# A change to a kernel

A Trainium2 kernel in raw Bass. Each change is traced through the code before it is run; then its result is given, and at the end why.

## The inputs

From the reference program:

~~~python
D_MODEL = 1024
BATCH = 1
SEQ = 512
DEPTH = 2
DEC_BATCH = 8
DEC_SEQ = 8
PAST_LEN = 4096
PAGE_SIZE = 128
N_MIXERS = 2
N_LAYERS_A = (DEPTH + 1) // 2
N_LAYERS_B = DEPTH // 2
PLE_DIM = 256
CONV_W = 4
D_RNN = 1536
N_BLOCKS_A = 6
BLOCK_A = D_RNN // N_BLOCKS_A
LRU_C = 8.0
INNER_M = 2 * D_MODEL
N_HEADS_M = 4
HEAD_DIM_M = INNER_M // N_HEADS_M
QKV_BLOCK = 4
N_QKV_BLOCKS = INNER_M // QKV_BLOCK
CHUNK_M = 64
D_FF = ((8 * D_MODEL + 3 * 256 - 1) // (3 * 256)) * 256
EPS = 1e-6
kernel_name = "hybrid_rglru_mlstm_decoder_step"
~~~

The reference program's inputs, by name, type and shape:

~~~text
x_prompt: float32 [1, 512, 1024]
x_sample: float32 [8, 8, 1024]
state_rglru_conv: float32 [1, 8, 3, 1536]
state_rglru_h: float32 [1, 8, 1536]
state_mlstm_conv: float32 [1, 8, 3, 2048]
state_mlstm_C: float32 [1, 8, 4, 512, 512]
state_mlstm_n: float32 [1, 8, 4, 512]
state_mlstm_m: float32 [1, 8, 4]
p_prompt: float32 [2, 1, 512, 256]
p_sample: float32 [2, 8, 8, 256]
norm_mix: float32 [2, 1024]
norm_ffn: float32 [2, 1024]
norm_final: float32 [1024]
rg_w_in: float32 [1, 1024, 3072]
rg_conv_w: float32 [1, 4, 1536]
rg_conv_b: float32 [1, 1536]
rg_w_r: float32 [1, 6, 256, 256]
rg_b_r: float32 [1, 1536]
rg_w_i: float32 [1, 6, 256, 256]
rg_b_i: float32 [1, 1536]
rg_lambda: float32 [1, 1536]
rg_w_out: float32 [1, 1536, 1024]
ml_w_in: float32 [1, 1024, 4096]
ml_conv_w: float32 [1, 4, 2048]
ml_conv_b: float32 [1, 2048]
ml_w_q: float32 [1, 512, 4, 4]
ml_w_k: float32 [1, 512, 4, 4]
ml_w_v: float32 [1, 512, 4, 4]
ml_w_gates: float32 [1, 6144, 8]
ml_b_gates: float32 [1, 8]
ml_norm: float32 [1, 2048]
ml_w_out: float32 [1, 2048, 1024]
ffn_w_up: float32 [2, 1024, 5632]
ffn_w_down: float32 [2, 2816, 1024]
ple_w_proj: float32 [2, 256, 1024]
ple_w_gate: float32 [2, 1024, 1024]
ple_b_gate: float32 [2, 1024]
~~~

## The kernel

This version passes the check below. Parts that the changes do not touch are left out, as marked.

~~~python
import itertools
from contextlib import ExitStack, contextmanager
import concourse.bass as bass
from concourse import mybir
F32 = mybir.dt.float32
F32R = mybir.dt.float32r
ALU = mybir.AluOpType
ACT = mybir.ActivationFunctionType
ds = bass.ds
P = 128
D_MODEL, SEQ, DEC_B, DEC_S = 1024, 512, 8, 8
N_STOK = DEC_B * DEC_S
GROUP_T = N_STOK // 2
T = SEQ + N_STOK
HALF_T = T // 2
HALF_TP = SEQ - HALF_T
D_RNN, INNER, D_FF, PLE = 1536, 2048, 2816, 256
CONV_W, TAIL = 4, 3
HEADS, HD = 4, 512
CX, CR, CI, CF = D_MODEL // P, D_RNN // P, INNER // P, D_FF // P
GROUPS = [(0, 8), (8, 8), (16, 6)]
# ... lines 22 to 30 left out
RING = 4
FIRST = 1
UNITS = 8
CSLOTS = 6
HALVES = 2 * UNITS * HEADS
HI_SLOTS, LO_SLOTS, RAW_SLOTS = (0, 1), (2, 3), (4, 5)
# ... lines 37 to 45 stand in the diff
OUT_SLABS = (11, 1, 6, 6)
OUT_AHEAD = (5, 1, 6, 6)
# ... lines 48 to 80 left out
TOKEN_TILES = [(i * P, min(P, T - i * P)) for i in range(-(-T // P))]
class Tally:
    looped = None
    def __init__(self, step=1):
        self.step, self.at, self.k, self.j, self.per = step, 0, 0, None, 0
    def adv(self, n=1):
        if self.j is None:
            assert Tally.looped is None, "a tally that the loop doesn't know"
            self.at += n
        else:
            self.k += n
        return self.now()
    def now(self):
        if self.j is None or not self.per:
            return (self.at + self.k) * self.step
        return self.j * (self.per * self.step) + (self.at + self.k) * self.step
# ... lines 97 to 99 left out
def loop(eng, n, per):
    with eng.Fori(0, n) as j:
        Tally.looped = per
        for t, p in per.items():
            t.j, t.per, t.k = j, p, 0
        yield j
        for t, p in per.items():
            assert t.k == p, (t.k, p)
            t.j, t.k, t.at = None, 0, t.at + p * n
        Tally.looped = None
def hybrid_trunk(nc, I, O):
    ctx = ExitStack()
    with ctx:
        def sb_in(stack, name, shape, dt=F32):
            return stack.enter_context(nc.sbuf_tensor(name, shape, dt))
        def sb(name, shape, dt=F32):
            return sb_in(ctx, name, shape, dt)
        credits = {}
        def sem(name, credit=0):
            s = ctx.enter_context(nc.semaphore(name))
            credits[id(s)] = credit
            return s
# ... lines 122 to 128 left out
        X = sb("X", [P, CX, T])
        RSTD = sb("RSTD", [P, T])
        SQUARE_SUM = sb("SQUARE_SUM", [P, 2, T])
        SQUARES = sb("SQUARES", [P, 2, T])
        IDENT = sb("IDENT", [P, P])
        ONES = sb("ONES", [P, P])
        VECS1 = sb("VECS1", [P, P])
        VECS2 = sb("VECS2", [P, P])
        LAM8 = sb("LAM8", [P, 3, CR])
        EPS_COL = sb("EPS_COL", [P, 1])
        RSTD_COLS = sb("RSTD_COLS", [P, 8])
# ... lines 140 to 158 left out
        def above(stack, name, kb):
            sb_in(stack, name, [P, kb * 256])
# ... lines 161 to 177 left out
        with ExitStack() as p1:
            above(p1, "weights1", 24)
            A_HI, A_LO = sb_in(p1, "A_HI", kb36, F32R), sb_in(p1, "A_LO", kb36, F32R)
            G_HI, G_LO = sb_in(p1, "G_HI", kb36, F32R), sb_in(p1, "G_LO", kb36, F32R)
            B_HI, B_LO = sb_in(p1, "B_HI", kb36, F32R), sb_in(p1, "B_LO", kb36, F32R)
# ... lines 183 to 189 stand in the diff
        with ExitStack() as p0:
            above(p0, "weights0", 24 + 36)
# ... lines 192 to 205 left out
        with ExitStack() as pl:
            above(pl, "weightsl", 24 + 36)
            X_ROWS = sb_in(pl, "X_ROWS", [P, len(TOKEN_TILES), D_MODEL])
            VEC_ROWS = sb_in(pl, "VEC_ROWS", [P, 2, P])
# ... lines 210 to 212 left out
        with ExitStack() as pj:
            above(pj, "weightsj", 24 + 36)
# ... lines 215 to 222 stand in the diff
            XM = XM_XC[:, 0:CI, :]
            XC = XM_XC[:, CI:2 * CI, :]
            with ExitStack() as p2a:
                above(p2a, "inputs2", 36)
# ... lines 227 to 251 left out
        EXP_NEG_M, DEN, SCALE_F = SQUARE_SUM[:, 0, :], SQUARE_SUM[:, 1, :], SQUARES[:, 1, :]
# ... lines 253 to 260 left out
        ps = ctx.enter_context(nc.psum_tensor("ps", [P, 8, 512], F32))
        psv = ps[:, :, :].rearrange("p (s m h) n -> p s m h n", s=2, m=2)
# ... lines 263 to 266 left out
        slab_used = sem("slab_used", 2 * RING)
        psum_freed = [sem("psum0_freed"), sem("psum1_freed")]
        misc_done = sem("misc_done", FIRST)
# ... lines 270 to 274 left out
        x_ready = sem("x_ready")
        xn_hi = sem("xn_hi")
        xn_ready = sem("xn_ready")
        sq_ready = sem("sq_ready")
        acc_ready = sem("acc_ready")
        acc_clear = sem("acc_clear")
        std_ready = sem("std_ready")
# ... lines 282 to 285 left out
        gelu_done, s_ready, a_ready = sem("gelu_done"), sem("s_ready"), sem("a_ready")
        v_in, v_ready, scan_done = sem("v_in"), sem("v_ready"), sem("scan_done", FIRST)
# ... lines 288 to 294 stand in the diff
        rows_ready = sem("rows_ready")
        lo_rows, gate_sel = sem("lo_rows"), sem("gate_sel")
# ... lines 297 to 305 left out
        cp_stored = [sem("cp_stored0"), sem("cp_stored1")]
        c_loaded = [sem(f"c_loaded{i}") for i in range(CSLOTS)]
        c_stored = [sem(f"c_stored{i}", 16 * FIRST) for i in range(CSLOTS)]
# ... lines 309 to 315 stand in the diff
            return t.rearrange("p m (h n) -> p m h n", h=2)
        def psum4(s):
# ... lines 318 to 323 stand in the diff
                    t[:, :, pre + SEQ:pre + SEQ + DEC_B * seg].rearrange("p m (b t) -> p m b t", b=DEC_B)[:, :, :, lead:lead + DEC_S])
        def tight(t):
# ... lines 326 to 330 left out
        def _(sp):
# ... lines 332 to 335 left out
            def slab(src):
                sp.wait_ge(lo_ready, lo_t.adv() - 4 + RING)
# ... lines 338 to 341 left out
            for i, (t0, n) in enumerate(TOKEN_TILES):
                src = I["x_prompt"][0, t0:t0 + n, :] if t0 < SEQ else I["x_sample"].rearrange("b t d -> (b t) d")
# ... lines 344 to 364 left out
            late_rows = [
# ... lines 366 to 368 left out
                (N_IN_ROWS[:, :], r("state_mlstm_n", "l b h (k p) -> (l b h k) p", p=P)),
                (VEC_ROWS[0:64, 1, :], r("ml_conv_w", "l w (c p) -> (l w c) p", p=P)),
# ... lines 371 to 377 stand in the diff
            for s in range(RG_N + 1):
                if s < RG_N:
                    for k in range(4):
                        rg_block_slab(next(n_rg), w_slab(rg_in, k, slice(s * 256 + D_RNN, s * 256 + D_RNN + 256)))
                if s == 0:
                    for dst, src in late_rows:
                        sp.dma_start(dst, src).then_inc(rows_loaded, 16)
# ... lines 385 to 412 left out
            def ple(layer):
                for m in range(4):
                    slab(w_slab(I["ple_w_proj"][layer], 0, slice(m * 256, m * 256 + 256)))
                with loop(sp, 2, {lo_t: 8}) as j:
                    for m in range(2):
                        for k in range(4):
                            slab(w_slab(I["ple_w_gate"][layer], k, ds(j * 512 + m * 256, 256)))
# ... lines 420 to 496 left out
            for g in range(2):
# ... lines 498 to 500 left out
                with loop(sp, 2, {lo_t: 8}) as j:
                    for m in range(2):
# ... lines 503 to 508 stand in the diff
            for dst, src in ((O["rg_conv_s"].rearrange("l b t d -> (l b t) d"), RG_ROWS[0:24, :]),
                             (O["rg_h_s"].rearrange("l b d -> (l b) d"), RG_ROWS[24:32, :]),
# ... lines 511 to 516 left out
                sp.dma_start(dst, src).then_inc(stored, 16)
            with nc.allow_non_contiguous_dma(reason="m, 36 numbers"):
# ... lines 519 to 530 stand in the diff
                sp.wait_ge(cp_stored[half], 16 * HEADS)
        @block.gpsimd
        def _(pool):
            slabs, step, conv_t, sq_t, misc = Tally(), Tally(), Tally(), Tally(), Tally()
            uses = [Tally(), Tally()]
            scans, ys = Tally(), Tally()
            phase = [0]
            def split_lo():
                n = slabs.adv()
                if isinstance(n, int) and n > TOTAL:
                    return
                pool.wait_ge(hi_ready, n)
                s = phase[0] % 4
                phase[0] += 1
                pool.tensor_tensor(W_LO[:, s], W_RAW[:, s], W_HI[:, s].bitcast(F32), ALU.subtract).then_inc(lo_ready, 1)
# ... lines 546 to 632 left out
            def ffn(gh=G_HI, gl=G_LO):
                for g, (g0, gn) in enumerate(GROUPS):
                    with loop(pool, gn // 2, {slabs: 8, ys: 1}) as j:
                        for k in range(8):
                            split_lo()
                        pool.wait_ge(y_hi, ys.adv())
                        g_lo(j, gh, gl, GATED)
                    ks = gn // 2
                    n = 4 if ks % 2 else 2
# ... lines 642 to 664 stand in the diff
            def fold(i):
                g = GATE_W[:, i * CI:i * CI + CI]
                link(pool.tensor_tensor(g, g, QKV_BLOCKS[:, i, 0:CI].unsqueeze(3).broadcast_to([P, CI, 4, 8]), ALU.mult))
            def row_selectors():
# ... lines 669 to 675 left out
                pool.tensor_scalar(LO_ROWS[:, :].unsqueeze(2), LO_BITS[:, :, 0:1], -1.0, None, ALU.mult).then_inc(lo_rows, 1)
# ... lines 677 to 723 left out
            def v_stack(h):
                for g in range(2):
                    t0 = SEQ + g * GROUP_T
# ... lines 727 to 731 left out
            def key_tokens(h):
                bank = at(h, "ks")
                pool.wait_ge(bank_freed[bank], FREED[h, "ks", bank])
                for g in range(2):
                    t0 = SEQ + g * GROUP_T
# ... lines 737 to 765 left out
            for g in range(2):
                with loop(pool, 2, {slabs: 8, ys: 2}) as j:
                    for m in range(2):
                        for k in range(4):
                            split_lo()
                        small_lo(4 * j + 2 * m, B_HI, B_LO)
                if g:
                    next_norm()
                with loop(pool, 2, {slabs: 8}) as j:
                    for m in range(2):
# ... lines 776 to 788 stand in the diff
                act.wait_ge(act_step, step.adv())
            def split_hi():
                n = slabs.adv()
                if isinstance(n, int) and n > TOTAL:
                    return
                s = phase[0] % 4
                phase[0] += 1
                act.wait_ge(raw_loaded[s], raw_t[s].adv())
                stand_alone(act)
                act.wait_ge(slab_used, n - 4 + 2 * RING)
                stand_alone(act)
                act.activation(W_HI[:, s], W_RAW[:, s], ACT.Copy).then_inc(hi_ready, 1)
            def split_per(n):
                return {slabs: n, **{t: n // 4 for t in raw_t}}
            def prep(c0, gain, hi, norm=True):
                act.wait_ge(x_ready, xr.adv())
                stand_alone(act)
                for m in range(2):
                    if gain is None:
                        ins = act.activation(hi[:, ds(c0 + m, 1), :], X[:, ds(c0 + m, 1), :], ACT.Copy)
                    else:
                        ins = act.activation(hi[:, ds(c0 + m, 1), :], X[:, ds(c0 + m, 1), :], ACT.Copy,
                                             scale=VECS1[:, ds(gain + c0 + m, 1)])
                ins.then_inc(xn_hi, 1)
                if norm:
                    before = sq_t.adv() - 1
                    if not is_zero(before):
                        act.wait_ge(acc_ready, before)
                        stand_alone(act)
                    act.activation(SQUARES[:, :, :], X[:, ds(c0, 2), :], ACT.Square).then_inc(sq_ready, 1)
            def std(s):
                uses[s].adv()
                act.wait_ge(misc_done, misc.adv() + FIRST)
                act.activation(RSTD[:, :].rearrange("p (h n) -> p h n", h=2), ps[:, 4 * s:4 * s + 2, 0:HALF_T], ACT.Sqrt,
                               bias=EPS_COL[:, :], scale=1.0 / D_MODEL).then_inc(psum_freed[s], 1)
# ... lines 824 to 959 left out
            def ffn(last_out, gh):
                for g, (g0, gn) in enumerate(GROUPS):
                    with loop(act, gn // 2, {**split_per(8), jobs: 8, uses[0]: 1, uses[1]: 1, blk: 1}) as j:
# ... lines 963 to 974 left out
                        act.activation(gh[:, ds(2 * j, 2), :], GATED[:, :, :], ACT.Copy).then_inc(y_hi, 1)
# ... lines 976 to 978 left out
                    if lastg:
                        act.wait_ge(misc_done, misc.adv() + FIRST)
                        act.activation(P_HI[:, :, 0:SEQ], ps[:, 0:4:2, 0:SEQ], ACT.Copy)
                        act.activation(P_HI[:, :, SEQ:T], ps[:, 1:4:2, 0:N_STOK], ACT.Copy).then_inc(pt_hi, 1)
                        uses[0].adv()
                    with loop(act, 4 // n, {**split_per(ks * n), jobs: ks * n, uses[0]: n // 2, uses[1]: n // 2,
                                            xr: n if lastg else 0}) as j:
                        for m in range(n):
                            for k in range(ks):
                                split_hi()
                            jobs.adv(ks)
# ... lines 990 to 1004 stand in the diff
                        act.wait_ge(slab_used, jobs.adv(4) + 2 * RING)
                        stand_alone(act)
                        s = (m + 1) % 2
                        uses[s].adv()
# ... lines 1009 to 1033 stand in the diff
                act.activation(XM_PAD[:, :, XB0:XB0 + DEC_B * SEG].rearrange("p m (b t) -> p m b t", b=DEC_B)[:, :, :, 0:TAIL],
                               ML_CONV_IN[:, 2 * n:2 * n + 2, :].rearrange("p m (b t) -> p m b t", b=DEC_B), ACT.Copy).then_inc(pads_ready, 1)
            def value(h, i):
                n, bank = TOKEN_TILES[i][1], at(h, f"v{i}")
                act.wait_ge(piece_done, DONE[h, f"v{i}"])
                act.activation(V_ROWS[0:n, i, :], ps[0:n, bank, :], ACT.Copy).then_inc(bank_freed[bank], 1)
# ... lines 1040 to 1221 left out
            for g in range(2):
# ... lines 1223 to 1226 left out
                with loop(act, 2, {**split_per(8), jobs: 8, uses[0]: 1, uses[1]: 1, blk: 2}) as j:
                    for m in range(2):
# ... lines 1229 to 1237 left out
                        act.activation(B_HI[:, ds(4 * j + 2 * m, 2), :], GATED[:, :, :], ACT.Copy).then_inc(y_hi, 1)
                if g:
                    act.wait_ge(acc_clear, 4)
                else:
                    root_mean(HEADS - 1, "hn", SEQ, N_STOK)
                with loop(act, 2, {**split_per(8), jobs: 8, uses[0]: 1, uses[1]: 1,
                                   **({xr: 2, sq_t: 2} if g else {})}) as j:
                    for m in range(2):
                        for k in range(4):
                            split_hi()
                        jobs.adv(4)
                        uses[m].adv()
                        if g:
# ... lines 1251 to 1261 stand in the diff
            uses = [Tally(), Tally()]
            ys = Tally()
            def link(ins):
                ins.then_inc(dve_step, 1)
                dve.wait_ge(dve_step, step.adv())
            def xn_lo(c0, gain, hi, lo):
                dve.wait_ge(xn_hi, hi_t.adv())
                if gain is None:
                    dve.tensor_tensor(lo[:, ds(c0, 2), :], X[:, ds(c0, 2), :], hi[:, ds(c0, 2), :].bitcast(F32),
                                      ALU.subtract).then_inc(xn_ready, 1)
                    return
                for m in range(2):
                    ins = dve.scalar_tensor_tensor(
                        lo[:, ds(c0 + m, 1), :], X[:, ds(c0 + m, 1), :], VECS1[:, ds(gain + c0 + m, 1)],
                        hi[:, ds(c0 + m, 1), :].bitcast(F32), ALU.mult, ALU.subtract)
                ins.then_inc(xn_ready, 1)
# ... lines 1278 to 1301 left out
            cl = [Tally(16), Tally(16)]
            def rstd(s):
# ... lines 1304 to 1311 stand in the diff
                dve.wait_ge(misc_done, misc.adv() + FIRST)
                uses[s].adv()
                dve.tensor_copy(X[:, :, t0:t0 + n],
                                ps[:, 4 * s:4 * s + 2, :].rearrange("p b (c t) -> p (b c) t", t=P)[:, :, 0:n])\
                    .then_inc(psum_freed[s], 1)
# ... lines 1317 to 1321 left out
            dve.wait_ge(misc_done, misc.adv() + FIRST)
            dve.tensor_copy(VECS1[:, :], ps[:, 4, 0:P]).then_inc(psum_freed[1], 1)
            dve.wait_ge(psum_freed[1], uses[1].adv())
            dve.nop().then_inc(vec1_ready, 1)
            dve.wait_ge(psum_freed[0], 3)
            for m in range(4):
                dve.nop().then_inc(x_ready, 1)
            for m in range(4):
                xn_lo(2 * m, G_MIX, A_HI, A_LO)
            dve.wait_ge(rms_ready, 1)
            dve.reciprocal(RSTD_COLS[:, 0:4], RSTD_COLS[:, 0:4])
            link(dve.reciprocal(RSTD_COLS[0:N_STOK, 4:5], RSTD_COLS[0:N_STOK, 4:5]))
            for i, (t0, n) in enumerate(TOKEN_TILES):
# ... lines 1335 to 1341 stand in the diff
                ins = dve.tensor_copy(dst, src)
                ins.then_inc(dve_step, 1)
                step.adv()
            uses[1].adv()
            dve.wait_ge(dve_step, step.now())
            dve.nop().then_inc(vecs_ready, 1)
            dve.nop().then_inc(psum_freed[1], 1)
            dve.wait_ge(misc_done, misc.adv() + FIRST)
            dve.tensor_copy(RSTD[:, 0:SEQ], ps[:, 4, 0:SEQ])
            dve.tensor_copy(RSTD[:, SEQ:T], ps[:, 5, 0:N_STOK]).then_inc(std_ready, 1)
            dve.wait_ge(std_ready, stds.adv())
            dve.nop().then_inc(psum_freed[1], 1)
# ... lines 1354 to 1492 left out
            def ffn(layer, hi, lo):
                for g, (g0, gn) in enumerate(GROUPS):
# ... lines 1495 to 1509 left out
                    last = g == len(GROUPS) - 1
                    if last:
                        dve.wait_ge(misc_done, misc.adv() + FIRST)
                        dve.wait_ge(pt_hi, layer + 1)
                        dve.tensor_tensor(P_LO[:, :, 0:SEQ], ps[:, 0:4:2, 0:SEQ], P_HI[:, :, 0:SEQ].bitcast(F32), ALU.subtract)
                        link(dve.tensor_tensor(P_LO[:, :, SEQ:T], ps[:, 1:4:2, 0:N_STOK], P_HI[:, :, SEQ:T].bitcast(F32), ALU.subtract))
                        dve.nop().then_inc(pt_ready, 1)
                        dve.nop().then_inc(psum_freed[0], 1)
                        uses[0].adv()
                    with loop(dve, 4 // n, {jobs: ks * n, uses[0]: n // 2, uses[1]: n // 2, hi_t: n if last else 0}) as j:
                        for m in range(n):
# ... lines 1521 to 1533 stand in the diff
                        dve.wait_ge(psum_freed[s], uses[s].adv())
# ... lines 1535 to 1554 stand in the diff
                for m in range(2):
                    c0 = 4 * j + 2 * m
                    n = ml.adv()
                    dve.wait_ge(slab_used, jobs.adv(4) + 2 * RING)
# ... lines 1559 to 1562 left out
                    dve.wait_ge(psum_freed[m], uses[m].adv())
# ... lines 1564 to 1787 left out
            for g in range(2):
# ... lines 1789 to 1805 left out
                if g:
                    dve.wait_ge(acc_clear, 4)
                with loop(dve, 2, {jobs: 8, uses[0]: 1, uses[1]: 1, **({hi_t: 2, sq_sum: 2} if g else {})}) as j:
                    for m in range(2):
                        add_to_x(4, m, 4 * j + 2 * m, bool(g))
                        if g:
                            xn_lo(4 * j + 2 * m, G_FFN + 8, A_HI, A_LO)
                            add_squares_of_x()
# ... lines 1814 to 1835 stand in the diff
            uses = [Tally(), Tally()]
            phase = [0]
            def use(s):
                before = uses[s].adv() - 1
                if not is_zero(before):
                    pe.wait_ge(psum_freed[s], before)
            def job(s, pairs, operand, before=None, first=0, last=None, own=False):
                if first == 0:
                    use(s)
                for i in range(first, pairs if last is None else last):
                    if before:
                        before(i)
                    if own:
                        pe.wait_ge(lo_dve, dve_slabs.adv())
                    else:
                        pe.wait_ge(lo_ready, slabs.adv() + RING)
                    w = phase[0] % 4
                    phase[0] += 1
                    for k in range(2):
                        hi, lo = operand(2 * i + k)
                        for m in range(2):
                            wc = slice(m * P, m * P + P)
                            for q, (a, x) in enumerate(((W_HI, hi), (W_HI, lo), (W_LO, hi))):
                                for h in range(2):
                                    ins = pe.matmul(ps[:, 4 * s + 2 * m + h, 0:HALF_T], a[:, w, k, wc], x[:, h * HALF_T:h * HALF_T + HALF_T],
                                                    start=i == 0 and k == 0 and q == 0,
                                                    stop=i == pairs - 1 and k == 1 and q == 2)
                    ins.then_inc(slab_used, 1)
# ... lines 1864 to 1870 left out
            def chunks(hi, lo):
                return lambda k: (hi[:, k, :], lo[:, k, :])
# ... lines 1873 to 1880 left out
            def x_rows(i, s):
                t0, n = TOKEN_TILES[i]
# ... lines 1883 to 1887 left out
                ins.then_inc(misc_done, 1)
# ... lines 1889 to 1895 left out
            pe.transpose(ps[:, 4, 0:P], VEC_ROWS[:, 0, :], IDENT[:, :]).then_inc(misc_done, 1)
            def between(i):
                pe.wait_ge(xn_ready, i + 1)
# ... lines 1899 to 1905 stand in the diff
                    for c in range(CI):
                        ins = pe.transpose(ps[:, 6, c * 24:c * 24 + 24], ML_IN_ROWS[:, c * P:c * P + P], IDENT[0:24, 0:24])
                    ins.then_inc(misc_done, 1)
                if i == 3:
                    use(1)
                    pe.wait_ge(diag_ready, 1)
                    for t0, n in TOKEN_TILES:
                        dst = ps[:, 4, t0:t0 + n] if t0 < SEQ else ps[:, 5, 0:n]
                        ins = pe.matmul(dst, ONES[0:n, :], DIAG[0:n, t0:t0 + n], start=True, stop=True)
                    ins.then_inc(misc_done, 1)
# ... lines 1916 to 1934 left out
            def ffn(layer, hi, lo, gh, gl, acc, xn0):
                for g, (g0, gn) in enumerate(GROUPS):
                    last = g == len(GROUPS) - 1
# ... lines 1938 to 1945 left out
                    if last:
                        turn_in(layer)
                    with loop(pe, 4 // n, {slabs: ks * n, uses[0]: n // 2, uses[1]: n // 2}) as j:
# ... lines 1949 to 1960 stand in the diff
                for c in range(2):
                    for i, (t0, n) in enumerate(TOKEN_TILES):
# ... lines 1963 to 1986 stand in the diff
                for s in range(2):
                    job(s, 4, chunks(B_HI, B_LO))
# ... lines 1989 to 2270 left out
            for g in range(2):
                if g:
                    states()
                if g == 0:
                    for b in range(4):
                        pe.wait_ge(bank_freed[b], max(n for (_, _, at), n in FREED.items() if at == b))
                    job(0, 4, chunks(A_HI, A_LO), lambda i: pe.wait_ge(xn_ready, 16 + i + 1))
# ... lines 2278 to 2282 left out
                else:
                    with loop(pe, 2, {slabs: 8, uses[0]: 1, uses[1]: 1}) as j:
                        for s in range(2):
                            job(s, 4, chunks(A_HI, A_LO))
                with loop(pe, 2, {slabs: 8, uses[0]: 1, uses[1]: 1}) as j:
                    for s in range(2):
# ... lines 2289 to 2297 stand in the diff
         ("rg_conv_s", (1, 8, 3, 1536)), ("rg_h_s", (1, 8, 1536)), ("ml_conv_s", (1, 8, 3, 2048)),
         ("ml_C_s", (1, 8, 4, 512, 512)), ("ml_n_s", (1, 8, 4, 512)), ("ml_m_s", (1, 8, 4))]
# ... lines 2300 to 2305 left out
    arrays, ins, outs = {}, {}, {}
# ... lines 2307 to 2309 left out
        ins[name] = nc.dram_tensor(f"in_{name}_dram", a.shape, _mybir.dt.from_np(a.dtype), kind="ExternalInput").ap()
    for name, shape in _OUTS:
# ... lines 2312 to 2315 left out
~~~

## The check

Each version is built for the chip and then run in the instruction-level simulator with its race detector on. The run must end, and the outputs must be finite and agree with the reference within bounds. A version can fail by a data race, a semaphore race, a deadlock, NaN or inf, wrong values, a read of memory that it has not written, or a refusal by the build. The simulator fills memory that was never written with NaN and refuses most reads of bytes that still belong to an earlier tile. The race detector takes semaphore waits and drains, with what follows from them, as order. Queue order serves between TensorE's matmuls and transposes, except in the row-tile case below; on another engine it does not order a compute instruction's write after an earlier compute instruction's read, whatever the distance. It also counts as data races, when nothing orders them, two engines on one PSUM bank and 32-partition quadrant, reads included; two matmuls from different row tiles of one tiling mode into one bank and quadrant; and two Pool instructions in which different Q7 cores both read or both write the same 16 partitions, the cores being counted from each operand's start partition. A wait on an engine's compute instruction covers its earlier compute instructions. Most reads of SBUF or PSUM bytes last written under another tensor's name are refused, padding included.

## Change 1, to the kernel above

~~~diff
--- before.py
+++ after.py
@@ -37,9 +37,8 @@
 STATES_STORED = [16 * (1 + len(range(slot, HALVES, CSLOTS))) for slot in range(CSLOTS)]
 UNIT_BANKS = (4, 5, 6, 7)
 VECS_LOADED = 16 * 7
-ROWS_LOADED = 16 * 9
+ROWS_LOADED = 16 * 8
 STATE_JOBS = 4
-X_PAIRS_DONE = 6 * CX // 2
 RG_N = 6
 RG_SLABS = 10 * RG_N
 DVE_SLABS = 4 * (RG_N - 1)
@@ -183,7 +182,8 @@
             GATE = sb_in(p1, "GATE", [P, 2, T])
             GATED = sb_in(p1, "GATED", [P, 2, T])
             P_ROWS = sb_in(p1, "P_ROWS", [P, len(TOKEN_TILES), PLE])
-            Y_ROWS = sb_in(p1, "Y_ROWS", [P, 2, D_MODEL])
+            GAIN_ROW = sb_in(p1, "GAIN_ROW", [P, D_MODEL])
+            sb_in(p1, "room1", [P, D_MODEL])
             RG_ROWS = sb_in(p1, "RG_ROWS", [36, D_RNN])
             ML_ROWS = sb_in(p1, "ML_ROWS", [27, INNER])
             N_ROWS = sb_in(p1, "N_ROWS", [P, 2, P])
@@ -215,8 +215,8 @@
             P_PROJ = sb_in(pj, "P_PROJ", [P, CX, T])
         P_HI, P_LO = G_HI[:, CX - 2:CX, :], G_LO[:, CX - 2:CX, :]
         with ExitStack() as pf:
-            above(pf, "weightsf", 24 + 72)
-            X_GAIN = sb_in(pf, "X_GAIN", [P, CX, T])
+            above(pf, "weightsf", 24 + 70)
+            Y_ROWS = sb_in(pf, "Y_ROWS", [P, len(TOKEN_TILES), D_MODEL])
         with ExitStack() as p2:
             above(p2, "weights2", 24)
             XM_XC = sb_in(p2, "XM_XC", [P, 2 * CI, T])
@@ -288,7 +288,9 @@
         y_ready, y_hi, y_lo = sem("y_ready"), sem("y_hi"), sem("y_lo", FIRST)
         silu_done = sem("silu_done")
         p_loaded, pt_hi, pt_ready = sem("p_loaded"), sem("pt_hi"), sem("pt_ready")
-        out_rows, stored, y_stored = sem("out_rows"), sem("stored"), [sem("y_stored0"), sem("y_stored1")]
+        stored, y_stored, y_tile = sem("stored"), sem("y_stored"), [sem(f"y_tile{i}") for i in range(len(TOKEN_TILES))]
+        gain_loaded, turned, gained, tile_sums = sem("gain_loaded"), sem("turned"), sem("gained"), sem("tile_sums")
+        last_gate, total_ready, last_root, last_rstd = sem("last_gate"), sem("total_ready"), sem("last_root"), sem("last_rstd")
         wqkv_loaded, wgr_loaded, et_ready = sem("wqkv_loaded"), sem("wgr_loaded"), sem("et_ready")
         xm_copied, xc_silu = sem("xm_copied"), sem("xc_silu")
         f_ready, ln_ready, t1_ready, er_ready, iws_in = sem("f_ready"), sem("ln_ready"), sem("t1_ready"), sem("er_ready"), sem("iws_in")
@@ -309,7 +311,7 @@
         sd_ready, h_done = sem("sd_ready"), sem("h_done")
         states_out, xf_ready = sem("states_out"), sem("xf_ready")
         G_MIX, G_FFN, C_RCW, C_RCB, C_BR, C_BI, C_LAM = 0, 16, 32, 80, 92, 104, 116
-        C_MCW, C_MCB, C_MN, C_PB, C_NF = 0, 64, 80, 96, 112
+        C_MCW, C_MCB, C_MN, C_PB = 0, 64, 80, 96
         def pair4(t):
             return t.rearrange("p m (h n) -> p (m h) n", h=2)
         def pair5(t):
@@ -318,6 +320,9 @@
             return ps[:, 4 * s:4 * s + 4, 0:HALF_T]
         def gelu_of(s):
             return GELU_T[:, :, :] if s < RG_N - 1 else XB_PAD[:, :, TAIL:TAIL + T]
+        ROW_SUMS = SQUARE_SUM[:, 0, 0:15].rearrange("p (k i) -> p k i", k=3)
+        ROW_TOTAL = SQUARE_SUM[:, 0, 16:21]
+        EARLY = 6 * P
         RB = RSTD[:, :].rearrange("p (h n) -> p h n", h=2).unsqueeze(1).broadcast_to([P, 2, 2, HALF_T])
         def padded(t, width, seg, lead, pre):
             return (t[:, :, pre:pre + SEQ],
@@ -371,7 +376,6 @@
                 (VEC_ROWS[64:80, 1, :], r("ml_conv_b", "l (c p) -> (l c) p", p=P)),
                 (VEC_ROWS[80:96, 1, :], r("ml_norm", "l (c p) -> (l c) p", p=P)),
                 (VEC_ROWS[96:112, 1, :], r("ple_b_gate", "l (c p) -> (l c) p", p=P)),
-                (VEC_ROWS[112:120, 1, :], r("norm_final", "(c p) -> c p", p=P)),
             ]
             assert 16 * len(late_rows) == ROWS_LOADED
             n_rg = itertools.count()
@@ -503,6 +507,9 @@
                         for k in range(4):
                             slab(w_slab(ml_out, 4 * g + k, ds(j * 512 + m * 256, 256)))
             load_p(1, h_done, 2 * HEADS)
+            for half in range(2):
+                sp.wait_ge(cp_stored[half], 16 * HEADS)
+            sp.dma_start(GAIN_ROW[:, :], I["norm_final"].rearrange("(o d) -> o d", o=1).broadcast_to([P, D_MODEL])).then_inc(gain_loaded, 16)
             ffn(1)
             ple(1)
             sp.wait_ge(states_out, 4)
@@ -519,12 +526,11 @@
                 sp.dma_start(O["ml_m_p"].rearrange("l b h -> h (l b)"), M_OUT[:, 0:1]).then_inc(stored, 16)
                 sp.dma_start(O["ml_m_s"].rearrange("l b h -> h (l b)"), M_OUT[:, 1:1 + DEC_B]).then_inc(stored, 16)
             for i, (t0, n) in enumerate(TOKEN_TILES):
-                sp.wait_ge(out_rows, i + 1)
+                sp.wait_ge(y_tile[i], 2)
                 dst = O["y_prompt"][0, t0:t0 + n, :] if t0 < SEQ else O["y_sample"].rearrange("b t d -> (b t) d")
-                sp.dma_start(dst, Y_ROWS[0:n, i % 2, :]).then_inc(y_stored[i % 2], 16)
+                sp.dma_start(dst, Y_ROWS[0:n, i, :]).then_inc(y_stored, 16)
             sp.wait_ge(stored, 16 * 10)
-            sp.wait_ge(y_stored[0], 16 * 3)
-            sp.wait_ge(y_stored[1], 16 * 2)
+            sp.wait_ge(y_stored, 16 * len(TOKEN_TILES))
             for slot in range(CSLOTS):
                 sp.wait_ge(c_stored[slot], 16 * len(range(slot, HALVES, CSLOTS)) + 16 * FIRST)
             for half in range(2):
@@ -642,23 +648,25 @@
                     with loop(pool, 4 // n, {slabs: ks * n}) as j:
                         for k in range(ks * n):
                             split_lo()
-            def ple(last):
+            def ple():
                 for k in range(4):
                     split_lo()
                 misc.adv()
                 next_norm()
-                for j in (range(2) if last else (None,)):
-                    if last:
-                        body(j)
-                    else:
-                        with loop(pool, 2, {slabs: 8}) as j:
-                            body(j)
+                with loop(pool, 2, {slabs: 8}) as j:
+                    body(j)
+            def last_ple():
+                for k in range(4 + 16):
+                    split_lo()
+                pool.wait_ge(gained, 8)
+                pool.wait_ge(last_rstd, 1)
+                pool.tensor_scalar(Y_ROWS[:, 3, 0:EARLY], Y_ROWS[:, 3, 0:EARLY], RSTD_COLS[:, 3:4], None, ALU.mult).then_inc(y_tile[3], 1)
             def body(j):
                 for m in range(2):
                     for k in range(4):
                         split_lo()
             ffn()
-            ple(False)
+            ple()
             def link(ins):
                 ins.then_inc(pool_step, 1)
                 pool.wait_ge(pool_step, step.adv())
@@ -776,13 +784,13 @@
                         for k in range(4):
                             split_lo()
             ffn()
-            ple(True)
+            last_ple()
         @block.scalar
         def _(act):
             slabs, step, sq_t, misc, jobs = Tally(), Tally(), Tally(), Tally(), Tally()
             raw_t = [Tally(16) for _ in range(4)]
             uses = [Tally(), Tally()]
-            xr, blk, conv_t = Tally(), Tally(), Tally()
+            xr, blk, conv_t, sums_t = Tally(), Tally(), Tally(), Tally()
             phase = [0]
             def link(ins):
                 ins.then_inc(act_step, 1)
@@ -990,15 +998,20 @@
                             uses[(m + lastg) % 2].adv()
                             if lastg:
                                 prep(4 * j + 2 * m, None, last_out, norm=False)
-            def ple(layer, P_HI, P_PROJ, gain, dst, acc0):
+            def project(P_PROJ):
                 for m in range(4):
                     split_hi()
                     s = (m + 1) % 2
                     uses[s].adv()
                     act.wait_ge(slab_used, jobs.adv() + 2 * RING)
                     act.activation(pair4(P_PROJ[:, 2 * m:2 * m + 2, :]), psum4(s), ACT.Copy).then_inc(psum_freed[s], 1)
+            def gate(s, c, bias):
+                return act.activation(GATE[:, c].rearrange("p (h n) -> p h n", h=2), psv[:, s, c, :, 0:HALF_T], ACT.Sigmoid,
+                                      bias=VECS2[:, ds(bias, 1)])
+            def ple(P_PROJ, gain, dst, acc0):
+                project(P_PROJ)
                 act.wait_ge(acc_clear, acc0)
-                def body(j):
+                with loop(act, 2, {**split_per(8), jobs: 8, uses[0]: 1, uses[1]: 1, xr: 2, sq_t: 2}) as j:
                     for m in range(2):
                         for k in range(4):
                             split_hi()
@@ -1009,25 +1022,53 @@
                         act.wait_ge(x_ready, xr.now())
                         stand_alone(act)
                         for c in range(2):
-                            ins = act.activation(GATE[:, c].rearrange("p (h n) -> p h n", h=2), psv[:, s, c, :, 0:HALF_T],
-                                                 ACT.Sigmoid, bias=VECS2[:, ds(C_PB + 8 * layer + 2 * m + c + 4 * j, 1)])
+                            ins = gate(s, c, C_PB + 2 * m + c + 4 * j)
                         ins.then_inc(psum_freed[s], 1)
-                        if dst is None:
-                            act.wait_ge(x_ready, xr.adv())
-                            act.wait_ge(acc_ready, sq_t.adv() - 1)
-                            act.activation(SQUARES[:, :, :], X[:, ds(4 * j + 2 * m, 2), :], ACT.Square).then_inc(sq_ready, 1)
-                        else:
-                            prep(4 * j + 2 * m, gain, dst)
-                if layer:
-                    for j in range(2):
-                        body(j)
-                else:
-                    with loop(act, 2, {**split_per(8), jobs: 8, uses[0]: 1, uses[1]: 1, xr: 2, sq_t: 2}) as j:
-                        body(j)
-                if dst is not None:
-                    std(1)
+                        prep(4 * j + 2 * m, gain, dst)
+                std(1)
+            def tile_sum(piece, i, src):
+                n, k = TOKEN_TILES[i][1], sums_t.adv()
+                if k > 2:
+                    act.wait_ge(tile_sums, k - 2)
+                act.activation(SQUARES[0:n, k % 2, 0:src.shape[-1]], src, ACT.Square, accum_out=ROW_SUMS[0:n, piece, i:i + 1]).then_inc(tile_sums, 1)
+            def last_ple(P_PROJ):
+                project(P_PROJ)
+                act.wait_ge(x_ready, xr.now())
+                for m in range(4):
+                    for k in range(4):
+                        split_hi()
+                    s = (m + 1) % 2
+                    if m == 3:
+                        for i in range(4):
+                            act.wait_ge(gained, i + 1)
+                            tile_sum(0, i, ps[:, 4 + i, :])
+                        act.wait_ge(gained, 5)
+                        tile_sum(0, 4, ps[0:N_STOK, 4, :])
+                        for i, (t0, n) in enumerate(TOKEN_TILES):
+                            act.wait_ge(gained, 6 + i // 2)
+                            tile_sum(1, i, ps[0:n, 5 + i // 2, i % 2 * 2 * P:i % 2 * 2 * P + 2 * P])
+                    act.wait_ge(slab_used, jobs.adv(4) + 2 * RING)
+                    uses[s].adv()
+                    if m:
+                        act.wait_ge(xf_ready, m)
+                    for c in range(2):
+                        ins = gate(s, c, C_PB + 8 + 2 * m + c)
+                        if m == 3:
+                            ins.then_inc(last_gate, 1)
+                    if m < 3:
+                        ins.then_inc(psum_freed[s], 1)
+                act.activation(RSTD_COLS[:, 7:8], EPS_COL[:, :], ACT.Sqrt)
+                for i, (t0, n) in enumerate(TOKEN_TILES):
+                    act.wait_ge(turned, 3 + i)
+                    tile_sum(2, i, ps[0:n, i, 0:2 * P])
+                act.wait_ge(total_ready, 1)
+                act.activation(RSTD_COLS[:, 0:5], ROW_TOTAL, ACT.Sqrt, bias=EPS_COL[:, :], scale=1.0 / D_MODEL).then_inc(last_root, 1)
+                act.wait_ge(last_rstd, 1)
+                for i in (0, 2, 4):
+                    n = TOKEN_TILES[i][1]
+                    act.activation(Y_ROWS[0:n, i, 0:EARLY], Y_ROWS[0:n, i, 0:EARLY], ACT.Copy, scale=RSTD_COLS[0:n, i:i + 1]).then_inc(y_tile[i], 1)
             ffn(A_HI, G_HI)
-            ple(0, P_HI, P_PROJ, G_MIX + 8, B_HI, 3)
+            ple(P_PROJ, G_MIX + 8, B_HI, 3)
             def ml_pads(n):
                 if n:
                     act.wait_ge(conv_done, RG_N + n + FIRST)
@@ -1251,11 +1292,7 @@
                             prep(4 * j + 2 * m, G_FFN + 8, A_HI)
             std(1)
             ffn(A_HI, G_HI)
-            ple(1, P_HI, P_PROJ, None, None, 5)
-            act.wait_ge(misc_done, misc.adv(2) + FIRST)
-            act.activation(RSTD_COLS[:, 0:4], ps[:, 4, 0:4], ACT.Sqrt, bias=EPS_COL[:, :], scale=1.0 / D_MODEL)
-            act.activation(RSTD_COLS[0:N_STOK, 4:5], ps[0:N_STOK, 4, 4:5], ACT.Sqrt, bias=EPS_COL[0:N_STOK, :], scale=1.0 / D_MODEL)\
-                .then_inc(psum_freed[1], 1)
+            last_ple(P_PROJ)
         @block.vector
         def _(dve):
             step, misc, jobs, hi_t, blk = Tally(), Tally(), Tally(), Tally(), Tally()
@@ -1304,8 +1341,7 @@
                 dve.wait_ge(psum_freed[s], uses[s].adv())
                 misc.adv()
                 dve.reciprocal(RSTD[:, :], RSTD[:, :]).then_inc(std_ready, 1)
-            stds, xf = Tally(), Tally()
-            xf.adv(X_PAIRS_DONE)
+            stds = Tally()
             give_credit(dve, conv_done, scan_done)
             def x_columns(i, s):
                 t0, n = TOKEN_TILES[i]
@@ -1335,7 +1371,7 @@
                 ins = dve.tensor_scalar(DIAG[0:n, t0:t0 + n], IDENT[0:n, 0:n], RSTD_COLS[0:n, i:i + 1], None, ALU.mult)
             ins.then_inc(diag_ready, 1)
             dve.wait_ge(misc_done, misc.adv() + FIRST)
-            for dst, src in ((VECS2[:, 0:120], ps[:, 4, P:P + 120]),
+            for dst, src in ((VECS2[:, 0:112], ps[:, 4, P:P + 112]),
                              (N_SAMPLES[:, :, :, :].rearrange("p b h k -> p (b h k)"), ps[:, 4, 256:384]),
                              (RG_STATE_IN[:, 0:CR, :].rearrange("p c r -> p (c r)"), ps[:, 5, 0:CR * 32]),
                              (ML_CONV_IN[:, :, :].rearrange("p c r -> p (c r)"), ps[:, 6, 0:CI * 24])):
@@ -1521,13 +1557,12 @@
                             add_to_x(ks, (m + last) % 2, 4 * j + 2 * m, last)
                             if last:
                                 xn_lo(4 * j + 2 * m, None, hi, lo)
-            def ple(layer, P_HI, P_LO, P_PROJ, gain, hi, lo):
+            def ple(P_PROJ, gain, hi, lo):
                 jobs.adv(4)
                 uses[0].adv(2)
                 uses[1].adv(2)
-                dve.wait_ge(acc_clear, 5 if layer else 3)
-                with loop(dve, 2, {jobs: 8, uses[0]: 1, uses[1]: 1, hi_t: 0 if hi is None else 2, step: 2,
-                                   xf: 2 if hi is None else 0, sq_sum: 2}) as j:
+                dve.wait_ge(acc_clear, 3)
+                with loop(dve, 2, {jobs: 8, uses[0]: 1, uses[1]: 1, hi_t: 2, step: 2, sq_sum: 2}) as j:
                     for m in range(2):
                         s = (m + 1) % 2
                         jobs.adv(4)
@@ -1535,20 +1570,49 @@
                         c0 = 4 * j + 2 * m
                         link(dve.tensor_tensor(GATE[:, :, :], GATE[:, :, :], P_PROJ[:, ds(c0, 2), :], ALU.mult))
                         dve.tensor_tensor(X[:, ds(c0, 2), :], X[:, ds(c0, 2), :], GATE[:, :, :], ALU.add).then_inc(x_ready, 1)
-                        if hi is not None:
-                            xn_lo(c0, gain, hi, lo)
-                        else:
-                            dve.wait_ge(x_ready, xf.adv())
-                            for c in range(2):
-                                ins = dve.tensor_scalar(X_GAIN[:, ds(c0 + c, 1), :], X[:, ds(c0 + c, 1), :],
-                                                        VECS2[:, ds(C_NF + c + c0, 1)], None, ALU.mult)
-                            ins.then_inc(xf_ready, 1)
+                        xn_lo(c0, gain, hi, lo)
                         add_squares_of_x()
-                if hi is not None:
-                    rstd(1)
-                    dve.wait_ge(std_ready, stds.adv())
+                rstd(1)
+                dve.wait_ge(std_ready, stds.adv())
+            def last_ple(P_PROJ):
+                jobs.adv(4)
+                uses[0].adv(2)
+                uses[1].adv(2)
+                link(dve.memset(SQUARE_SUM[:, 0, 0:16], 1.0))
+                for m in range(3):
+                    s = (m + 1) % 2
+                    jobs.adv(4)
+                    dve.wait_ge(psum_freed[s], uses[s].adv())
+                    link(dve.tensor_tensor(GATE[:, :, :], GATE[:, :, :], P_PROJ[:, 2 * m:2 * m + 2, :], ALU.mult))
+                    dve.tensor_tensor(X[:, 2 * m:2 * m + 2, :], X[:, 2 * m:2 * m + 2, :], GATE[:, :, :], ALU.add).then_inc(xf_ready, 1)
+                dve.wait_ge(gain_loaded, 16)
+                dve.wait_ge(turned, 1)
+                for i in range(4):
+                    dve.tensor_tensor(Y_ROWS[:, i, 0:4 * P], ps[:, 4 + i, :], GAIN_ROW[:, 0:4 * P], ALU.mult).then_inc(gained, 1)
+                dve.wait_ge(turned, 2)
+                dve.tensor_tensor(Y_ROWS[0:N_STOK, 4, 0:4 * P], ps[0:N_STOK, 4, :], GAIN_ROW[0:N_STOK, 0:4 * P], ALU.mult).then_inc(gained, 1)
+                for i in (0, 2):
+                    dve.tensor_tensor(Y_ROWS[:, i:i + 2, 4 * P:EARLY], ps[:, 5 + i // 2, :].rearrange("p (i c) -> p i c", i=2),
+                                      GAIN_ROW[:, 4 * P:EARLY].unsqueeze(1).broadcast_to([P, 2, 2 * P]), ALU.mult).then_inc(gained, 1)
+                dve.tensor_tensor(Y_ROWS[0:N_STOK, 4, 4 * P:EARLY], ps[0:N_STOK, 7, 0:2 * P], GAIN_ROW[0:N_STOK, 4 * P:EARLY], ALU.mult).then_inc(gained, 1)
+                for c in range(2):
+                    dve.wait_ge(last_gate, c + 1)
+                    link(dve.tensor_tensor(GATE[:, c, :], GATE[:, c, :], P_PROJ[:, 6 + c, :], ALU.mult))
+                    dve.tensor_tensor(X[:, 6 + c, :], X[:, 6 + c, :], GATE[:, c, :], ALU.add).then_inc(xf_ready, 1)
+                dve.wait_ge(tile_sums, 10)
+                link(dve.tensor_tensor(ROW_TOTAL, ROW_SUMS[:, 0, :], ROW_SUMS[:, 1, :], ALU.add))
+                dve.wait_ge(tile_sums, 15)
+                dve.tensor_tensor(ROW_TOTAL, ROW_TOTAL, ROW_SUMS[:, 2, :], ALU.add).then_inc(total_ready, 1)
+                dve.wait_ge(last_root, 1)
+                dve.reciprocal(RSTD_COLS[:, 0:5], RSTD_COLS[:, 0:5]).then_inc(last_rstd, 1)
+                dve.wait_ge(last_rstd, 1)
+                for i, (t0, n) in enumerate(TOKEN_TILES):
+                    dve.scalar_tensor_tensor(Y_ROWS[0:n, i, EARLY:], ps[0:n, i, 0:2 * P], RSTD_COLS[0:n, i:i + 1],
+                                             GAIN_ROW[0:n, EARLY:], ALU.mult, ALU.mult).then_inc(y_tile[i], 1)
+                    if i == 1:
+                        dve.tensor_scalar(Y_ROWS[:, 1, 0:EARLY], Y_ROWS[:, 1, 0:EARLY], RSTD_COLS[:, 1:2], None, ALU.mult).then_inc(y_tile[1], 1)
             ffn(0, A_HI, A_LO)
-            ple(0, P_HI, P_LO, P_PROJ, G_MIX + 8, B_HI, B_LO)
+            ple(P_PROJ, G_MIX + 8, B_HI, B_LO)
             ml = Tally()
             link(dve.memset(XM_PAD[:, :, 0:TAIL], 0.0))
             with loop(dve, 4, {jobs: 8, uses[0]: 1, uses[1]: 1, ml: 2, step: 6}) as j:
@@ -1814,22 +1878,7 @@
             rstd(1)
             dve.wait_ge(std_ready, stds.adv())
             ffn(1, A_HI, A_LO)
-            ple(1, P_HI, P_LO, P_PROJ, None, None, None)
-            dve.wait_ge(psum_freed[1], uses[1].adv())
-            misc.adv(2)
-            dve.reciprocal(RSTD_COLS[:, 0:4], RSTD_COLS[:, 0:4])
-            dve.reciprocal(RSTD_COLS[0:N_STOK, 4:5], RSTD_COLS[0:N_STOK, 4:5]).then_inc(std_ready, 1)
-            dve.wait_ge(std_ready, stds.adv())
-            for i, (t0, n) in enumerate(TOKEN_TILES):
-                s = i % 2
-                if i:
-                    dve.wait_ge(misc_done, misc.adv() + FIRST)
-                if i >= 2:
-                    dve.wait_ge(y_stored[s], 16 * (i // 2))
-                dve.tensor_scalar(Y_ROWS[0:n, s, :].rearrange("p (b c) -> p b c", b=2), ps[0:n, 4 * s:4 * s + 2, :],
-                                  RSTD_COLS[0:n, i:i + 1], None, ALU.mult).then_inc(out_rows, 1)
-                dve.wait_ge(out_rows, i + 1)
-                dve.nop().then_inc(psum_freed[s], 1)
+            last_ple(P_PROJ)
         @block.tensor
         def _(pe):
             slabs, dve_slabs = Tally(), Tally()
@@ -1899,7 +1948,7 @@
                 if i == 2:
                     pe.wait_ge(rows_loaded, ROWS_LOADED)
                     use(1)
-                    pe.transpose(ps[:, 4, P:P + 120], VEC_ROWS[0:120, 1, :], IDENT[0:120, 0:120])
+                    pe.transpose(ps[:, 4, P:P + 112], VEC_ROWS[0:112, 1, :], IDENT[0:112, 0:112])
                     pe.transpose(ps[:, 4, 256:384], N_IN_ROWS[:, :], IDENT[:, :])
                     for c in range(CR):
                         pe.transpose(ps[:, 5, c * 32:c * 32 + 32], RG_IN_ROWS[:, c * P:c * P + P], IDENT[0:32, 0:32])
@@ -1949,12 +1998,6 @@
                         for m in range(n):
                             job((m + last) % 2, ks, chunks(gh, gl), lambda i: pe.wait_ge(y_lo, y_done[0] + i + 1 + FIRST))
                     y_done[0] += ks
-            def turn_out(i):
-                (t0, n), s = TOKEN_TILES[i], i % 2
-                use(s)
-                for c in range(CX):
-                    ins = pe.transpose(ps[0:n, 4 * s + c // 4, (c % 4) * P:(c % 4) * P + P], X_GAIN[:, c, t0:t0 + n], IDENT[:, :])
-                ins.then_inc(misc_done, 1)
             def turn_in(layer):
                 pe.wait_ge(p_loaded, 32 * (layer + 1))
                 use(0)
@@ -1963,24 +2006,50 @@
                         dst = ps[:, 2 * c, t0:t0 + n] if t0 < SEQ else ps[:, 2 * c + 1, 0:n]
                         ins = pe.transpose(dst, P_ROWS[0:n, i, c * P:c * P + P], IDENT[0:n, 0:n])
                 ins.then_inc(misc_done, 1)
-            def ple(layer, P_HI, P_LO, hi, lo, acc, xn0):
+            def project(layer, P_HI, P_LO):
                 pe.wait_ge(pt_ready, layer + 1)
                 for m in range(4):
                     job((m + 1) % 2, 1, chunks(P_HI, P_LO))
+            def ple(P_HI, P_LO, hi, lo, xn0):
+                project(0, P_HI, P_LO)
                 with loop(pe, 2, {slabs: 8, uses[0]: 1, uses[1]: 1}) as j:
                     for m in range(2):
                         job((m + 1) % 2, 4, chunks(hi, lo), lambda i: pe.wait_ge(xn_ready, xn0 + i + 1))
-                if layer:
-                    pe.wait_ge(xf_ready, 4)
-                    turn_out(0)
-                    use(1)
-                    pe.wait_ge(acc_ready, acc)
-                    for i, (t0, n) in enumerate(TOKEN_TILES):
-                        for k in range(2):
-                            ins = pe.matmul(ps[0:n, 4, i:i + 1], SQUARE_SUM[:, k, t0:t0 + n], ONES[:, 0:1], start=k == 0, stop=k == 1)
-                    ins.then_inc(misc_done, 1)
+            def turn_out(i, c, bank, c0):
+                t0, n = TOKEN_TILES[i]
+                return pe.transpose(ps[0:n, bank, c0:c0 + P], X[:, c, t0:t0 + n], IDENT[:, :])
+            def last_ple(P_HI, P_LO, hi, lo, xn0):
+                project(1, P_HI, P_LO)
+                for m in range(3):
+                    job((m + 1) % 2, 4, chunks(hi, lo), lambda i: pe.wait_ge(xn_ready, xn0 + i + 1))
+                def between(i):
+                    if i == 1:
+                        use(1)
+                        pe.wait_ge(xf_ready, 2)
+                        for t in range(4):
+                            for c in range(4):
+                                ins = turn_out(t, c, 4 + t, c * P)
+                        ins.then_inc(turned, 1)
+                    if i == 3:
+                        pe.wait_ge(xf_ready, 3)
+                        pe.wait_ge(tile_sums, 4)
+                        for c in range(4):
+                            turn_out(4, c, 4, c * P)
+                        for t in range(5):
+                            for c in range(2):
+                                ins = turn_out(t, 4 + c, 5 + t // 2, t % 2 * 2 * P + c * P)
+                        ins.then_inc(turned, 1)
+                job(0, 4, chunks(hi, lo), between)
+                pe.wait_ge(last_gate, 2)
+                pe.wait_ge(tile_sums, 10)
+                for c in range(2):
+                    pe.wait_ge(xf_ready, 4 + c)
+                    for t in range(5):
+                        ins = turn_out(t, 6 + c, t, c * P)
+                        if c:
+                            ins.then_inc(turned, 1)
             ffn(0, A_HI, A_LO, G_HI, G_LO, 4, 4)
-            ple(0, P_HI, P_LO, A_HI, A_LO, None, 8)
+            ple(P_HI, P_LO, A_HI, A_LO, 8)
             job(0, 4, chunks(B_HI, B_LO), starts(8, 12))
             job(1, 4, chunks(B_HI, B_LO))
             with loop(pe, 3, {slabs: 8, uses[0]: 1, uses[1]: 1}) as j:
@@ -2289,9 +2358,7 @@
                         job(s, 4, chunks(B_HI, B_LO), lambda i: pe.wait_ge(y_lo, y0 + 4 * g + i + 1 + FIRST))
             y_done[0] += 8
             ffn(1, A_HI, A_LO, G_HI, G_LO, 12, 20)
-            ple(1, P_HI, P_LO, A_HI, A_LO, 16, 24)
-            for i in range(1, len(TOKEN_TILES)):
-                turn_out(i)
+            last_ple(P_HI, P_LO, A_HI, A_LO, 24)
 _OUTS = [("y_prompt", (1, 512, 1024)), ("y_sample", (8, 8, 1024)),
          ("rg_conv_p", (1, 1, 3, 1536)), ("rg_h_p", (1, 1, 1536)), ("ml_conv_p", (1, 1, 3, 2048)),
          ("ml_C_p", (1, 1, 4, 512, 512)), ("ml_n_p", (1, 1, 4, 512)), ("ml_m_p", (1, 1, 4)),
~~~

### Trace

1. Hunks in order.
   - Constants: `ROWS_LOADED` 144 to 128; `X_PAIRS_DONE` goes.
   - SBUF: the old two-slot `Y_ROWS` becomes `GAIN_ROW` plus `room1`; `X_GAIN` becomes a five-tile `Y_ROWS` at 24+70.
   - Semaphores: `out_rows` goes; `y_tile`, `gain_loaded`, `turned`, `gained`, `tile_sums`, `last_gate`, `total_ready`, `last_root`, `last_rstd` come.
   - Views: `ROW_SUMS`, `ROW_TOTAL` in `SQUARE_SUM[:, 0, 0:21]`; `EARLY` = 768.
   - SP: no `norm_final` row; a `GAIN_ROW` load; new output waits.
   - Pool, ACT, DVE, PE: `ple` serves layer 0 and `last_ple` layer 1; `turn_out` transposes X directly, partly inside the last gate job. VECS2 shrinks to 112 columns.

2. Constants and space. One late row leaves the list, so 9 becomes 8 and the printed assert holds. The highest VECS2 column now read is 96+8+6+1 = 111, inside 112. `GAIN_ROW` and `room1` take 4 KiB each, exactly the old 2·4 KiB. `Y_ROWS` is 5·4 = 20 KiB from 94 KiB, ending at 114 KiB, where `X_GAIN` (18 KiB from 96) also ended. No growth.

3. What lies under `Y_ROWS`? The definition of `kb36` is left out; if each such tensor is [P, 8, T], or 18 KiB, G_LO spans 78 to 96 and B_HI 96 to 114. The new 2 KiB then fall on the end of G_LO, where `P_LO = G_LO[:, CX - 2:CX, :]` lives. Can DVE overwrite P_LO while projection matmuls read it? DVE's first write to `Y_ROWS` follows `dve.wait_ge(turned, 1)`. PE raises that in the fourth gate job, after all of `project(1, ...)`, and the Trainium skill's tensor engine page has matmuls complete in program order. P_LO is dead by then, and B_HI was last used before ffn(1).

4. `GAIN_ROW` load. It is issued before ffn(1)'s slabs, into bytes that the mLSTM phase may have used. SP first goes through `load_p(1, h_done, 2 * HEADS)` and the two `cp_stored` waits, both at final counts. By its last out-projection slab SP has also seen `lo_ready` for the slab four earlier. That split needed ACT's `slab_used` for four more back, which puts PE beyond `states()`. The tensors under these bytes are in left-out lines, so a remaining reader cannot be excluded or shown. Could the `cp_stored` wait hang? The same totals were awaited at the end before, and no such store is printed between the two places. DVE reads the row after `gain_loaded` 16.

5. PE and `use` counts. `project` takes s = 1, 0, 1, 0; gates m = 0, 1, 2 take s = 1, 0, 1; the last job takes s = 0. At its i = 1, `use(1)` waits until ACT has freed gate m = 2, so banks 4 to 7 are free. `xf_ready` 2 means X chunks 0 to 3 are final. Sixteen transposes fill banks 4 to 7 and `turned` becomes 1. The job's open sums are in banks 0 to 3, so the transposes do not disturb them.

6. Does `between(3)` deadlock? PE waits for `xf_ready` 3 and `tile_sums` 4. ACT at m = 3 first makes all four splits; the last needs only the last slab of m = 2 consumed. Then it waits for `gained` 1 to 4, which DVE gives after `turned` 1 and its m = 2 add. Nothing there needs the fourth pair. `gained` 5 needs `turned` 2, which PE raises after `tile_sums` 4, before ACT's wait on the job. The chain has no cycle.

7. Bank sharing between ACT and DVE. DVE multiplies bank 4+i and increments `gained`; ACT squares bank 4+i after `gained` i+1, while DVE is on the next bank. After `tile_sums` 4 PE rewrites banks 4 to 7, all read by both engines. On the second round DVE reads 4, 5, 6, 7 at `gained` 5, 6, 7, 8, and ACT's `6 + i // 2` gives 6, 6, 7, 7, 8. Every ACT read follows the DVE read of its bank.

8. The last chunk. Gate c = 0 reads banks 0 and 1, c = 1 banks 2 and 3. PE waits for `last_gate` 2 and `tile_sums` 10 before writing banks 0 to 4; bank 4's two readers finished by `tile_sums` 5. `xf_ready` is 3, then 4 and 5, matching `4 + c`. `turned` goes 3 to 7 and ACT reads bank i after 3+i, while PE writes later banks. DVE's final PSUM reads come after `last_rstd`, hence after all 15 sums. No bank is shared.

9. GATE reuse. ACT overwrites GATE for m after `xf_ready` m, raised by the add that read it; m = 0 is behind `x_ready`. In the split last pair DVE works on GATE[:, 0] while ACT writes GATE[:, 1], disjoint bytes.

10. Row sums. Are rows 64 to 127 of tile 4 ever written? `link(dve.memset(SQUARE_SUM[:, 0, 0:16], 1.0))` covers every sum, and ACT's first accumulator write follows `gained` 1, after the memset. Old readers of SQUARE_SUM ended before DVE's last `std_ready` wait. SQUARES alternates by k % 2, and k > 2 waits for `tile_sums` k−2, so a slot's earlier write is done. The root then covers all 128 partitions with 3.0 or a real sum.

11. Same-engine order on DVE. ROW_TOTAL is linked before its second add; RSTD_COLS is awaited by `last_rstd` after the reciprocal, which also covers the earlier `Y_ROWS` writes before tile 1 is rescaled. ACT and Pool wait for `last_rstd`, Pool also for `gained` 8 = 4+1+2+1. The dummy Sqrt writes column 7, which no printed line reads.

12. Output counts. DVE adds one to every `y_tile[i]`; ACT adds one for 0, 2, 4, DVE for 1, Pool for 3. Each reaches 2. The two writers of a tile take columns below and above 768. `y_stored` is awaited only at 80, all five stores.

13. Operands. Each DVE instruction has one PSUM tensor at most, all from partition 0; Pool touches SBUF only; transposes are fp32 into PSUM, at most 128 columns each. An accumulator output on ACTIVATE is a feature the skill's ScalarE page gives.

14. Removed waits. `acc_clear` 5, `acc_ready` and `misc_done` of the last norm go with their increments and the Pool `next_norm` call. Squares are now of gain-free X rows, and gain and 1/rms are each applied once to all 1024 columns, so the value is unchanged.

15. No printed line yields a fault. The riskiest access is the early `GAIN_ROW` DMA over bytes whose former tenants are partly unseen; `sp.wait_ge(cp_stored[half], 16 * HEADS)` with the `h_done` count is what closes it. The next riskiest, the rewriting of banks 4 to 7, is closed by `pe.wait_ge(tile_sums, 4)`. The forecast is a pass, with a data race on `GAIN_ROW` as the main remaining risk.

Verdict before the run: it passes the check (chance of passing: 76 in 100).

### Result

The version passed the check. It also gave the right result on a Trainium2 chip.

## Why change 1 passed

A near version failed with a data race:

~~~text
PsumBankConflict: PSUM bank conflict (core 0): Activation READ(ps) and the earlier PE WRITE(ps) both use PSUM bank 0, partitions 0-31, and nothing orders them: the earlier instruction is PE instruction #12845 and engine Activation is only synchronized with PE instructions through #12844.
Prior Instruction I-17996 :  PE Matmult out=[dt.float32@ps_set+384:[[4096, 128], [1, 128]]] in=[dt.float32@IDENT_set:[[128, 128], [1, 128]], dt.float32@X_set+4160:[[4608, 128], [1, 128]]] start_tensor_calc=True stop_tensor_calc=True is_transpose=True tile_size=(128, 128) tile_position=(0, 0)  update:S[turned]++1
[cut]
~~~

From that version to this one:

~~~diff
--- before.py
+++ after.py
@@ -40,5 +40,4 @@
 ROWS_LOADED = 16 * 8
 STATE_JOBS = 4
-X_PAIRS_DONE = 6 * CX // 2
 RG_N = 6
 RG_SLABS = 10 * RG_N
@@ -1062,5 +1061,5 @@
                 for i, (t0, n) in enumerate(TOKEN_TILES):
                     act.wait_ge(turned, 3 + i)
-                    tile_sum(2, i, ps[0:n, i // 2, i % 2 * 2 * P:i % 2 * 2 * P + 2 * P])
+                    tile_sum(2, i, ps[0:n, i, 0:2 * P])
                 act.wait_ge(total_ready, 1)
                 act.activation(RSTD_COLS[:, 0:5], ROW_TOTAL, ACT.Sqrt, bias=EPS_COL[:, :], scale=1.0 / D_MODEL).then_inc(last_root, 1)
@@ -1609,5 +1608,5 @@
                 dve.wait_ge(last_rstd, 1)
                 for i, (t0, n) in enumerate(TOKEN_TILES):
-                    dve.scalar_tensor_tensor(Y_ROWS[0:n, i, EARLY:], ps[0:n, i // 2, i % 2 * 2 * P:i % 2 * 2 * P + 2 * P], RSTD_COLS[0:n, i:i + 1],
+                    dve.scalar_tensor_tensor(Y_ROWS[0:n, i, EARLY:], ps[0:n, i, 0:2 * P], RSTD_COLS[0:n, i:i + 1],
                                              GAIN_ROW[0:n, EARLY:], ALU.mult, ALU.mult).then_inc(y_tile[i], 1)
                     if i == 1:
@@ -2043,8 +2042,9 @@
                 job(0, 4, chunks(hi, lo), between)
                 pe.wait_ge(last_gate, 2)
+                pe.wait_ge(tile_sums, 10)
                 for c in range(2):
                     pe.wait_ge(xf_ready, 4 + c)
                     for t in range(5):
-                        ins = turn_out(t, 6 + c, t // 2, t % 2 * 2 * P + c * P)
+                        ins = turn_out(t, 6 + c, t, c * P)
                         if c:
                             ins.then_inc(turned, 1)
~~~

The easiest place to break is the tail, where PE is still writing the last X chunk of later tiles while ACT is already squaring earlier ones. ACT goes tile by tile on `act.wait_ge(turned, 3 + i)`, so it may read tile 0 while PE still transposes tiles 1 to 4. This is sound only because `turn_out(t, 6 + c, t, c * P)` gives each tile its own bank: when `turned` is 3 + i, both halves of bank i are written and PE has only later banks left.

The near version packed two tiles into a bank with `t // 2`. Its message names a PE write at ps+384 that reads X at 4160. That is 1·256 + 128, and 7·576 + 128: tile 1, chunk 7, in bank 0. ACT was ordered only through #12844, the instruction just before, evidently tile 0's last transpose. So the ACT read is likely `tile_sum(2, 0, ...)`, on other columns of the same bank. The rule, in the check and on the Trainium skill's PSUM page, goes by bank and quadrant, not by address.

DVE's final reads follow all 15 sums, so the shared banks did not expose them. Bank 4 is newly used here; `last_gate` 2 already follows ACT's ten sums, and `pe.wait_ge(tile_sums, 10)` states it. Dropping that wait was not run.

The trace in hindsight. Step 8 decided it: it gives `turned` 3 to 7 and notes that ACT reads bank i while PE writes later banks, which is what the near version lacked. Step 15 ranked `GAIN_ROW` and banks 4 to 7 as riskiest, whereas the near failure lay in bank 0 of the tail; the closing argument for that was nevertheless on the page. Step 3 rested on an assumed shape for `kb36`, and step 4 on unseen tenants under `GAIN_ROW`; the pass shows that neither hid a fault that the check finds, though it does not confirm the shape, and the right result on the chip agrees.

To carry over. When a consumer on another engine is released tile by tile from PSUM, check that no later tile still to be written shares a bank and quadrant with the released one, even at disjoint columns, unless that write is ordered after the consumer's access.
